# A change to a kernel

A Trainium2 kernel in raw Bass. Each change is traced through the code before it is run; then its result is given, and at the end why.

## The inputs

From the reference program:

~~~python
D_MODEL = 1024
BATCH = 1
SEQ = 256
DEPTH = 2
N_MIXERS = 4
D_FF = 2816
NORM_EPS = 1e-6
GN_EPS = 1e-5
ROPE_THETA = 10000.0
Q_BLOCK = 128
NEG_INF = -1e30
A_HEADS = 16
A_HEAD_DIM = 64
A_PATTERNS = ((128, 1), (512, 4), (2048, 16))
A_GROUPS = len(A_PATTERNS)
A_WIDTH = A_GROUPS * A_HEADS * A_HEAD_DIM
B_HEADS = 16
B_NOPE = 64
B_ROPE = 32
B_QK = B_NOPE + B_ROPE
B_VDIM = 64
B_Q_RANK = 384
B_KV_RANK = 256
C_HEADS = 8
C_KDIM = 128
C_VDIM = 256
C_CHUNK = 128
D_WIDTH = 1024
D_BLOCKS = 4
D_BLOCK = D_WIDTH // D_BLOCKS
D_CONV = 4
LRU_C = 8.0
f32 = jnp.float32
CTX_LEN = 256
GRID_W = 64
MLP_HIDDEN = 4 * D_MODEL
N_MOD = 6
NEG_INF_2 = -1e30
ATTN_HEADS = 16
ATTN_KV_HEADS = 4
ATTN_GROUP = ATTN_HEADS // ATTN_KV_HEADS
HEAD_DIM = D_MODEL // ATTN_HEADS
WINDOW = 128
ATTN_BLOCK = 128
ROPE_BASE = 10000.0
ROPE_AXIS_DIM = HEAD_DIM // 2
ROPE_FREQS = ROPE_AXIS_DIM // 2
GLA_HEADS = 4
GLA_KEY_DIM = D_MODEL // 2
GLA_VAL_DIM = D_MODEL
GLA_DK = GLA_KEY_DIM // GLA_HEADS
def setup_inputs(seed=0):
    out = dict(first_inputs(seed))
    for name, value in second_inputs(seed + 1).items():
        if name != "x":
            out[name + "_2"] = value
    return out
def setup_inputs(seed=0):
    import zlib
    import numpy as np
    out = dict(_drawn_inputs(seed))
    spreads = {}
    factors = {'a_q_gain': 5.801,
     'a_k_gain': 6.342,
     'b_q_a_gain': 6.968,
     'b_kv_a_gain': 3.906,
     'b_q_gain': 7.056,
     'b_k_gain': 6.516,
     'g_pre_mix_2': 5.454,
     'g_post_mix_2': 28.539,
     'g_pre_mlp_2': 23.847,
     'g_post_mlp_2': 31.843,
     'attn_sink_2': 8.0,
     'gla_gate_bias_2': 4.216,
     'gla_g_norm_2': 56.04}
    for name, (base, spread) in spreads.items():
        noise = np.random.default_rng([zlib.crc32(name.encode()), seed]).standard_normal(out[name].shape)
        drawn = base * np.exp(spread * noise) if base else spread * noise
        out[name] = jnp.asarray(drawn.astype(out[name].dtype))
    for name, factor in factors.items():
        out[name] = (out[name] * factor).astype(out[name].dtype)
    return out
~~~

## The kernel

This version passes the check below. Parts that the changes do not touch are left out, as marked.

~~~python
import math
import numpy as np
import concourse.bass as bass
import concourse.mybir as mybir
from concourse.alu_op_type import AluOpType as ALU
F32 = mybir.dt.float32
F32R = mybir.dt.float32r
I32 = mybir.dt.int32
ACT = mybir.ActivationFunctionType
AX = mybir.AxisListType.X
D = 1024
KT = 8
# ... lines 13 to 16 left out
NW = 3
# ... lines 18 to 27 left out
AX_C = 1664
# ... lines 29 to 37 left out
    for tb in range(2):
# ... lines 39 to 46 left out
        at = MASK_B + (0 if tb == 0 else 128)
# ... lines 48 to 52 left out
    for tb in range(2):
# ... lines 54 to 66 left out
    for at, half in ((0, 32), (32, 16)):
# ... lines 68 to 76 left out
        self.handle, self.step, self.n, self.at = handle, step, 0, {}
        self.fresh = set()
    def up(self, key):
        assert key not in self.fresh, key
        self.fresh.add(key)
        self.n += self.step
        self.at[key] = self.n
        return self.handle, self.step
    def name(self, key):
        self.at[key] = self.n
class Idle:
    def then_inc(self, handle, step):
        return self
# ... lines 90 to 96 left out
    def wait_ge(self, signal, key):
        if self.counting:
            return
        value = signal.at[key]
        if self.past.get(signal, 0) < value:
            self.past[signal] = value
            self.e.wait_ge(signal.handle, value)
# ... lines 104 to 110 left out
class Program:
# ... lines 112 to 117 left out
        self.lin, self.turned, self.summed, self.spread = s["lin"], s["turned"], s["summed"], s["spread"]
        self.scored, self.weighed, self.modded, self.gla_mm = s["scored"], s["weighed"], s["modded"], s["gla_mm"]
        self.hi, self.r_act, self.xh, self.hh, self.silu = s["hi"], s["r_act"], s["xh"], s["hh"], s["silu"]
        self.sq_act, self.evac, self.expd, self.a_step, self.y_act = s["sq_act"], s["evac"], s["expd"], s["a_step"], s["y_act"]
        self.lo, self.r_dve, self.col, self.xl, self.mean = s["lo"], s["r_dve"], s["col"], s["xl"], s["mean"]
        self.diag, self.rstd_, self.gated_, self.prod, self.res = s["diag"], s["rstd"], s["gated"], s["prod"], s["res"]
        self.maxed, self.rotated, self.emptied, self.o_done = s["maxed"], s["rotated"], s["emptied"], s["o_done"]
        self.v_step, self.y_dve, self.mod = s["v_step"], s["y_dve"], s["mod"]
        self.ones, self.sq, self.powd, self.mul, self.hl = s["ones"], s["sq"], s["powd"], s["mul"], s["hl"]
        self.p_step, self.norm, self.res_pool = s["p_step"], s["norm"], s["res_pool"]
# ... lines 128 to 143 left out
    def place(self):
        nc = self.nc
        at = (nc.sbuf_base + 63) // 64 * 64
# ... lines 147 to 149 left out
        def take(n):
            nonlocal at
            here = at
# ... lines 153 to 158 stand in the diff
        self.XHB = sb("XH", [128, 4096], F32R, x_at)[:].rearrange("p (h k t) -> p h k t", h=2, k=KT)
        self.XLB = sb("XL", [128, 4096], F32R, x_at + 16384)[:].rearrange("p (h k t) -> p h k t", h=2, k=KT)
        self.XH = [self.XHB[:, h] for h in range(2)]
        self.XL = [self.XLB[:, h] for h in range(2)]
# ... lines 163 to 173 left out
        self.rstd_at = at
        self.rstd = f("rstd", 512)[:]
        self.cst_at = at
# ... lines 177 to 197 left out
        self.PS = nc.alloc_psum_tensor("PS", [128, 8, 512], F32)
        I = self.CST
        self.ident = I[:, IDENT:IDENT + 128]
        self.phase_views()
    def phase_views(self):
        v, H, X0, X1 = self.view, self.h_at, self.x_at, self.x_at + 16384
# ... lines 204 to 232 left out
        self.gK = v(H, 1024, [128, 2048]).rearrange("p (h t) -> p h t", h=4)
        self.gV = v(H, 3072, [128, 4096]).rearrange("p (b d) -> p b d", b=4)
        self.gG = v(H, 7168, [128, 2048]).rearrange("p (b d) -> p b d", b=2)
        self.gO = v(H, 9216, [128, 2048]).rearrange("p (b d) -> p b d", b=2)
# ... lines 237 to 248 stand in the diff
        self.gnr = v(U, 1280, [128, 256])
        self.gAT = [v(U, 1536 + 256 * e, [128, 256]) for e in range(2)]
        self.gS = [[v(U, 2048 + 256 * (4 * e + i), [128, 256]) for i in range(4)] for e in range(2)]
# ... lines 252 to 255 left out
        self.Y = v(H, 8192, [128, 4096]).rearrange("p (h k t) -> p h k t", h=2, k=KT)
# ... lines 257 to 263 left out
        self.bank, self.bank_of = [[] for _ in range(8)], {}
# ... lines 265 to 326 left out
        at = [c for c, (src, nk, nn, tag) in enumerate(self.stream) if tag == "grid"][0]
        gla = [c for c, (src, nk, nn, tag) in enumerate(self.stream) if tag == "gla"][0]
# ... lines 329 to 341 left out
    def pe_chunk(self, src, nk, nn, tag=""):
        c = len(self.stream)
        self.stream.append((src, nk, nn, tag))
        view = lambda t: t[:, 0:nk * nn].rearrange("p (k n) -> p k n", k=nk)
        if tag == "mod":
            return c, view(self.raw[c % NRAW]), None
        self.parted.append(c)
        return c, view(self.WH[(len(self.parted) - 1) % NW]), view(self.WL[c % NRAW])
    def act_begin(self, n=1, held=0):
        act = self.act
        for i in range(n):
            self.act_begun += 1
            while self.act_split < len(self.parted) and self.parted[self.act_split] < self.act_begun + AHEAD - (held if i + 1 == n else 0):
                q = self.act_split
                j = self.parted[q]
                _, nk, nn, _ = self.stream[j]
                act.wait_ge(self.raws[j % NRAW], j)
                if q >= NW:
                    act.wait_ge(self.lin, self.parted[q - NW])
                act.e.activation(self.WH[q % NW][:, 0:nk * nn], self.raw[j % NRAW][:, 0:nk * nn], ACT.Copy).then_inc(*self.hi.up(j))
                self.act_split += 1
    def dve_begin(self, n=1, held=0):
        dve = self.dve
        for i in range(n):
            self.dve_begun += 1
            while self.dve_split < len(self.parted) and self.parted[self.dve_split] < self.dve_begun + AHEAD - (held if i + 1 == n else 0):
                q = self.dve_split
                j = self.parted[q]
                _, nk, nn, _ = self.stream[j]
                dve.wait_ge(self.hi, j)
                wh = self.WH[q % NW][:, 0:nk * nn]
                dve.e.tensor_tensor(self.WL[j % NRAW][:, 0:nk * nn], self.raw[j % NRAW][:, 0:nk * nn], wh.bitcast(F32), ALU.subtract).then_inc(*self.lo.up(j))
                self.dve_split += 1
    def pe_bank(self, b):
        for signal, key in self.bank[b]:
            self.pe.wait_ge(signal, key)
    def empties(self, banks, *by):
        for b in banks:
            self.bank[b] = by
    def mm(self, out, l, r, start, stop, skip=False):
        return self.pe.e.matmul(out, l, r, start=start, stop=stop, skip_group_check=skip)
    def mm3(self, out, l, r, start, stop):
        (lh, ll), (rh, rl) = l, r
        self.mm(out, lh, rh, start, False)
        self.mm(out, lh, rl, False, False)
        return self.mm(out, ll, rh, False, stop)
    def tr(self, out, i, n=128):
        return self.pe.e.transpose(out, i, self.ident if n == 128 else self.CST[0:n, IDENT:IDENT + n])
    def x_of(self, tag, h):
        return lambda kt: (self.XH[h][:, kt, :], self.XL[h][:, kt, :], [(self.xl, (tag, kt))])
# ... lines 392 to 401 left out
    def pe_linear(self, src, x, b0, T, name, tag="", mid=None):
        pe = self.pe
        K, nn = src.shape
        nb, nk_all = nn // 128, K // 128
        step = 4 if nn > 256 else 8
        for k0 in range(0, nk_all, step):
            nk = min(step, nk_all - k0)
            c, wh, wl = self.pe_chunk(src[k0 * 128:(k0 + nk) * 128, :], nk, nn, tag)
            for b in range(nb):
                out = self.PS[:, b0 + b, 0:T]
                if T == 512:
                    out = self.PS[:, b0 + b, :].rearrange("p (h t) -> p h t", h=2)
                for k in range(nk):
                    kt = k0 + k
                    xh, xl, ready = x(kt)
                    pe.wait_ge(self.lo, c)
                    for signal, key in ready:
                        pe.wait_ge(signal, key)
                    if kt == 0:
                        self.pe_bank(b0 + b)
                    o = slice(b * 128, b * 128 + 128)
                    m = self.mm3(out, (wh[:, k, o], wl[:, k, o]), (xh, xl), kt == 0, kt == nk_all - 1)
            m.then_inc(*self.lin.up(c))
            if mid and k0 + 2 * step >= nk_all and k0 + step < nk_all:
                mid()
        self.lin.name(name)
    def pe_tokens(self, src, tag, h, b, at, name, wtag=""):
        pe = self.pe
        K, nn = src.shape
        c, wh, wl = self.pe_chunk(src, K // 128, nn, wtag)
        for tb in range(2):
            xs = slice(tb * 128, tb * 128 + 128)
# ... lines 434 to 444 left out
        for tb in range(2):
# ... lines 446 to 455 left out
        for tb in range(2):
# ... lines 457 to 465 left out
        for tb in range(2):
# ... lines 467 to 480 left out
    def dve_spread(self, tag, h, b):
        dve, ps, dg, rs = self.dve, self.PS[:, b, 256:512], self.std[:, 256 * h:256 * h + 256], self.rstd[:, 256 * h:256 * h + 256]
        for tb in range(2):
# ... lines 484 to 534 left out
    def start_sp(self):
        sp, A = self.sp, self.A
        by_tokens = lambda a: a.rearrange("(b p) d -> p b d", p=128)
# ... lines 538 to 596 left out
        dve, at = self.dve, 0
# ... lines 598 to 631 left out
        up = lambda key: self.v_step.up(key)
# ... lines 633 to 696 left out
        H = self.hidden(256, lambda kt: (tag, kt // 4))
# ... lines 698 to 730 left out
        nxt, slot, at = self.FEEDS[s]
# ... lines 732 to 745 left out
    def swiglu_dve(self, s):
        dve, tag, PS = self.dve, f"f{s}", self.PS
        three = lambda t: t.rearrange("p (b t) -> p b t", t=256)
        rs = self.rstd[:, 256:512].unsqueeze(1)
# ... lines 750 to 770 left out
        nxt, slot, at = self.FEEDS[s]
# ... lines 772 to 781 left out
    def swiglu_pool(self, s):
        pool, tag = self.pool, f"f{s}"
        three = lambda t: t.rearrange("p (b t) -> p b t", t=256)
        rs = self.rstd[:, 256:512].unsqueeze(1)
# ... lines 786 to 826 left out
    def prenorm_dve(self, tag, h, l, sub, XF, free):
        dve = self.dve
        gain, bias = self.MA[:, l, 2 * sub, :, 1 - h], self.MOD[:, l, 24 * sub:24 * sub + 8, 1 - h]
        rs = self.rstd[:, 256 * h:256 * h + 256]
# ... lines 831 to 841 left out
    def modulation_pe(self):
        pe, PS = self.pe, self.PS
# ... lines 844 to 851 left out
        before = None
        for l in range(2):
            w = self.A["w_mod_2"][l]
            for n in range(12):
                for k0 in (0, 4):
                    c, wr, _ = self.pe_chunk(w[k0 * 128:k0 * 128 + 512, n * 512:n * 512 + 512], 4, 512, "mod")
# ... lines 858 to 907 left out
        before = None
# ... lines 909 to 962 left out
        pe, PS = self.pe, self.PS
# ... lines 964 to 1052 left out
        act, PS = self.act, self.PS
# ... lines 1054 to 1112 left out
    def dilated_dve(self):
        dve, PS = self.dve, self.PS
        ss, rs = self.small[:, 16:24], self.small[:, 24:32]
# ... lines 1116 to 1188 left out
    def dilated_pool(self):
        pool = self.pool
        ss, rs = self.small[:, 16:24], self.small[:, 24:32]
        XR, QR = [self.TMP[:, 512 * i:512 * i + 512] for i in range(2)], [self.TMP[:, 1024 + 512 * i:1536 + 512 * i] for i in range(2)]
        f = lambda t: t.rearrange("p (b h d) -> p b h d", b=2, h=4)
        two = lambda t: t.rearrange("p (b h) -> p b h", b=2)
        tr = lambda a: self.TR[:, a:a + 2].unsqueeze(2).to_broadcast([128, 2, 4])
        emptied = None
# ... lines 1197 to 1205 left out
                pool.e.tensor_tensor(two(ss), two(ss), tr(6), ALU.mult).then_inc(*self.p_step.up(key("ss")))
# ... lines 1207 to 1231 left out
        pe, PS = self.pe, self.PS
# ... lines 1233 to 1244 left out
        for _ in range(FILL_LATENTS):
# ... lines 1246 to 1254 left out
        def up(src, kt0, nk, nn, b0, name):
            c, wh, wl = self.pe_chunk(src, nk, nn)
            for tb in range(2):
                xs = slice(tb * 128, tb * 128 + 128)
                for k in range(nk):
                    pe.wait_ge(self.lo, c)
                    pe.wait_ge(self.xl, ("latc", kt0 + k))
                    if k == 0:
                        self.pe_bank(b0 + tb)
                    m = self.mm3(PS[:, b0 + tb, 0:nn], (self.bCH[:, kt0 + k, xs], self.bCL[:, kt0 + k, xs]), (wh[:, k, :], wl[:, k, :]), k == 0, k == nk - 1)
            m.then_inc(*self.lin.up(c))
            self.lin.name(name)
# ... lines 1267 to 1332 left out
    def latent_act(self):
        act, PS, sm, CQ = self.act, self.PS, self.small, self.bCQ
        ss, sskr = sm[:, 16:20], sm[:, 24:26]
# ... lines 1336 to 1347 left out
        junk = self.bT[0]
        before = (self.evac, ("lat", "in", 2))
        for tb in range(2):
# ... lines 1351 to 1354 left out
        for tb in range(2):
# ... lines 1356 to 1358 left out
        for _ in range(FILL_LATENTS):
# ... lines 1360 to 1418 left out
    def latent_dve(self):
        dve, PS, sm, CQ = self.dve, self.PS, self.small, self.bCQ
        rs, sskr = sm[:, 20:24], sm[:, 24:26]
# ... lines 1422 to 1433 left out
        for tb in range(2):
# ... lines 1435 to 1437 left out
        for _ in range(FILL_LATENTS):
# ... lines 1439 to 1527 left out
    def latent_pool(self):
        pool, sm, CQ = self.pool, self.small, self.bCQ
        ss, rs = sm[:, 16:20], sm[:, 20:24]
# ... lines 1531 to 1570 left out
    def pe_halves(self, src, tags, out, hooks, name, tag=""):
# ... lines 1572 to 1574 left out
        for h in (1, 0):
            for b in range(4):
                bank, at = out(h, b)
                for kt in range(KT):
                    c, wh, wl = blocks[kt // 4]
# ... lines 1580 to 1596 left out
    def to_y_act(self, key, half, h, p, lin, first, last, free=()):
# ... lines 1598 to 1609 left out
    def to_y_dve(self, key, half, h, p, lin, before):
        dve = self.dve
        y, _ = self.y_of(half, h)
# ... lines 1613 to 1618 left out
    def gated_dve(self, tag, h, q, l, sub, rms, y):
        dve = self.dve
        Y, g, rs = self.Y[:, h], self.MA[:, l, 2 * sub + 1, :, 1 - h], self.rstd[:, 256 * h:256 * h + 256]
# ... lines 1622 to 1631 left out
    def gated_pool(self, tag, h, q, l, sub, rms, y):
        pool = self.pool
        Y4, R = self.Y[:, h, 4 * q:4 * q + 4, :], self.R[:, h, 4 * q:4 * q + 4, :]
        g, rs = self.MA[:, l, 2 * sub + 1, 4 * q:4 * q + 4, 1 - h], self.rstd[:, 256 * h:256 * h + 256]
# ... lines 1636 to 1639 left out
        pool.e.tensor_tensor(Y4, Y4, rs.unsqueeze(1).to_broadcast([128, 4, 256]), ALU.mult).then_inc(*self.p_step.up((tag, "gate", 1)))
        pool.wait_ge(self.p_step, (tag, "gate", 1))
        pool.e.tensor_tensor(Y4, Y4, g.unsqueeze(2).to_broadcast([128, 4, 256]), ALU.mult).then_inc(*self.p_step.up((tag, "gate", 2)))
# ... lines 1643 to 1688 left out
    def pe_halves_of(self, src, xs, tags, out, hooks, name):
# ... lines 1690 to 1692 left out
        for h in (1, 0):
            for b in range(4):
                bank, at = out(h, b)
                for kt in range(KT):
                    c, wh, wl = blocks[kt // 4]
                    xh, xl, ready = xs(kt)
# ... lines 1699 to 1735 left out
        PS = self.PS
# ... lines 1737 to 1798 left out
        PS = self.PS
# ... lines 1800 to 1817 left out
    def mlp_pe(self, l):
        w_in, w_out = self.A["w_mlp_in_2"][l], self.A["w_mlp_out_2"][l]
        T = 256 if l else 512
        per, nb = 4096 // T, 1024 // T
        xs = self.x_of("glan1", 1) if l else self.x_both(("gridn1", "gridn0"))
# ... lines 1823 to 1844 left out
    def mlp_act(self, l):
        act = self.act
        T = 256 if l else 512
# ... lines 1848 to 1903 left out
    def mlp_pool(self, l):
        pool = self.pool
        T = 256 if l else 512
# ... lines 1907 to 1933 left out
    def grid_pe(self):
        pe, PS, TMP = self.pe, self.PS, self.TMP
# ... lines 1936 to 1939 left out
        def proj(n, b0):
            c, wh, wl = self.pe_chunk(w_qkv[:, 256 * n:256 * n + 256], 8, 256, "grid")
            for tb in range(4):
                h, o = tb // 2, tb % 2
                xs = slice(o * 128, o * 128 + 128)
# ... lines 1945 to 2031 left out
        for _ in queries(0):
# ... lines 2033 to 2049 left out
    def grid_act(self):
        act, PS, TMP = self.act, self.PS, self.TMP
# ... lines 2052 to 2066 left out
        for h in range(2):
            act.e.activation(self.cV[:, 2 * h:2 * h + 2, :].rearrange("p b c -> p (b c)"), PS[:, 2 + h, :], ACT.Copy).then_inc(*self.evac.up(("grid", "in", 5, h)))
        self.act_begin()
        def queries(g):
# ... lines 2071 to 2081 left out
            act.e.activation(qf[s][:, 0:2, :].rearrange("p b n -> p (b n)"), PS[:, 0, :], ACT.Copy).then_inc(*self.evac.up(("grid", "in", g, 0)))
            act.wait_ge(self.p_step, ("grid", "turn", g - 1 if g else 4, 1))
            act.e.activation(xr, PS[:, 1, :], ACT.Copy).then_inc(*self.evac.up(("grid", "in", g, 1)))
# ... lines 2085 to 2087 left out
            for pair in range(2):
                act.wait_ge(self.turned, ("grid", "q", g, pair))
                if g > 1:
                    act.wait_ge(self.weighed, ("grid", g - 2, 15))
                act.e.activation(self.cQT[s][:, pair, :], PS[:, self.bank_of["grid", "q", g, pair], :], ACT.Copy).then_inc(*self.evac.up(("grid", "q", g, pair)))
        def score(g, i):
# ... lines 2094 to 2098 left out
            act.e.activation(self.cSM[u][:, 0:n + 1], self.cSM[u][:, 0:n + 1], ACT.Exp, bias=nm[:, u:u + 1], scale=0.125, accum_out=dens[seg][:, 4 * o + hd:4 * o + hd + 1]).then_inc(*self.expd.up(("grid", g, i)))
        def turn_p(g, i):
# ... lines 2101 to 2104 left out
            if (g, i) > (0, 1):
                act.wait_ge(self.weighed, ("grid", g, i - 2) if i > 1 else ("grid", g - 1, i + 14))
            act.e.activation(self.cPT[0][:, 0:n * 128], PS[:, self.bank_of["grid", "p", g, i], 0:n * 128], ACT.Copy).then_inc(*self.evac.up(("grid", "p", g, i)))
        for _ in queries(0):
# ... lines 2109 to 2123 left out
    def grid_dve(self):
        dve, PS = self.dve, self.PS
# ... lines 2126 to 2133 left out
        for g in range(4):
            dve.wait_ge(self.turned, ("grid", "k", g))
            dve.e.tensor_copy(self.cKT[:, g, :], PS[:, 4 + g % 2, :]).then_inc(*self.emptied.up(("grid", "k", g)))
# ... lines 2137 to 2151 left out
        def turn_p(g, i):
# ... lines 2153 to 2156 left out
            if (g, i) > (0, 1):
                dve.wait_ge(self.weighed, ("grid", g, i - 2) if i > 1 else ("grid", g - 1, i + 14))
            dve.e.tensor_copy(self.cPT[1][:, 0:n * 128], PS[:, self.bank_of["grid", "p", g, i], 0:n * 128]).then_inc(*self.emptied.up(("grid", "p", g, i)))
        def pv(g, i):
# ... lines 2161 to 2163 left out
            dve.wait_ge(self.weighed, ("grid", g, i))
# ... lines 2165 to 2170 left out
            t.then_inc(*self.o_done.up(("grid", g, seg)))
# ... lines 2172 to 2185 left out
    def grid_pool(self):
# ... lines 2187 to 2195 left out
        for n in (4, 0, 1, 2, 3):
# ... lines 2197 to 2202 left out
            for b in range(2):
# ... lines 2204 to 2209 left out
                pool.e.tensor_tensor(x[:, b], x[:, b], C[:, b].unsqueeze(1).to_broadcast([128, 4, 64]), ALU.mult).then_inc(*self.p_step.up(("grid", "cos", n, b)))
# ... lines 2211 to 2215 left out
    def gla_sp(self):
        sp, A = self.sp, self.A
        wd = self.gWD.rearrange("p (k e r) -> p k e r", e=2, k=KT)
        sp.wait_ge(self.o_done, ("grid", 3, 1))
# ... lines 2220 to 2222 left out
        for d in range(2):
            sp.e.dma_start(wd[:, :, d, :], A["gla_w_gate_down_2"][0, d].rearrange("(k p) r -> p k r", p=128)).then_inc(*self.ld_gate.up(("down", d)))
# ... lines 2225 to 2227 left out
        sp.e.dma_start(self.gnr, A["gla_g_norm_2"][0].partition_broadcast(128)).then_inc(*self.ld_gate.up("gate"))
    def gla_pe(self):
        pe, PS = self.pe, self.PS
        w, w_o = self.A["gla_w_in_2"][0], self.A["gla_w_o_2"][0]
        tags = {1: "mlp0n1", 0: "mlp0n0"}
# ... lines 2233 to 2248 stand in the diff
                pe.wait_ge(self.lo, c)
                for tb in tbs:
                    h, xs = tb // 2, slice(tb % 2 * 128, tb % 2 * 128 + 128)
                    for k in range(4):
                        kt = k0 + k
                        if kt == 0:
                            self.pe_bank(b0 + tb)
                        m = self.mm3(PS[:, b0 + tb, :], (self.XH[h][:, kt, xs], self.XL[h][:, kt, xs]), (wh[:, k, :], wl[:, k, :]), kt == 0, kt == 7)
# ... lines 2257 to 2286 stand in the diff
            pe.wait_ge(self.v_step, ("gla", "ki", h, d))
            self.pe_bank(b)
            for tb in range(2):
                o = slice(tb * 128, tb * 128 + 128)
                self.mm(PS[:, b, o], self.gki[d][:, o], gqd[:, o], True, True).then_inc(*self.scored.up(("gla", h, d, tb)))
            self.empties([b], (self.emptied, ("gla", "at", h, d)))
            cols = slice(h * 256, h * 256 + 256)
            pe.wait_ge(self.evac, ("gla", "ke", h, d))
            for i in range(4):
                ub = 4 + (4 * d + i) % 2
                U = PS[:, ub, 0:256]
                self.pe_bank(ub)
                pe.wait_ge(self.evac, ("gla", "v", 1))
                if i == 0:
                    for c in range(2):
                        m = self.mm(U, self.gKE[d][:, c, :], self.gV[:, c, cols], c == 0, c == 1)
                else:
                    c = i - 1 if d == 0 else 4 - i
                    rows = slice(64 * (c % 2), 64 * (c % 2) + 64)
# ... lines 2306 to 2316 stand in the diff
                for c in range(2):
# ... lines 2318 to 2338 stand in the diff
        a = 128 + 4 * (2 * (h % 2) + d)
        return self.small[:, a:a + 4]
    def gla_x(self, h):
        i = min(h, 1)
        return self.gA[i], self.gN[i], self.gB[i], self.gX[i]
    def gla_act(self):
        act, PS = self.act, self.PS
        lat = lambda v: v[:, 256:512].rearrange("p (c t) -> p c t", t=64)
# ... lines 2347 to 2364 stand in the diff
                    for e in range(2):
# ... lines 2366 to 2372 stand in the diff
            act.wait_ge(self.a_step, ("gla", "exp", h))
            act.e.activation(a, a, ACT.Ln, bias=1.0).then_inc(*self.a_step.up(("gla", "ln", h)))
            yield
# ... lines 2376 to 2384 left out
            B, xs = [b[:, 0, :], g[:, 1, :]], [g[:, 0, :], X]
            for d in range(2):
# ... lines 2387 to 2389 left out
                else:
                    act.wait_ge(self.p_step, ("gla", "x", h, 1))
                act.e.activation(xs[d], xs[d], ACT.Exp, scale=1 / 16).then_inc(*self.a_step.up(("gla", "ke", h, d)))
# ... lines 2393 to 2414 stand in the diff
                act.wait_ge(self.gla_mm, ("state", h - 1, d, 3))
            act.e.activation(self.gKE[d].rearrange("p b d -> p (b d)"), PS[:, 2 + d, :], ACT.Copy).then_inc(*self.evac.up(("gla", "ke", h, d)))
# ... lines 2417 to 2438 stand in the diff
    def gla_dve(self):
        dve, PS = self.dve, self.PS
        lat = lambda v: v[:, 256:512].rearrange("p (c t) -> p c t", t=64)
        rs = self.small[:, 178:180]
        TRI = self.TRI.rearrange("p (e t) -> p e t", e=2)
        self.dve_begin(2, 1)
# ... lines 2445 to 2457 stand in the diff
            yield
            dve.wait_ge(self.a_step, ("gla", "ln", h))
            dve.wait_ge(self.v_step, ("gla", "least", h, 1))
            dve.e.tensor_tensor(g, g, a, ALU.subtract).then_inc(*self.v_step.up(("gla", "log", h)))
            yield
            dve.wait_ge(self.v_step, ("gla", "log", h))
            dve.wait_ge(self.ld_masks, "gla")
            for d in range(2):
                dve.e.tensor_tensor_scan(b[:, d, :], self.CST[:, 0:512], g[:, d, :], 0.0, ALU.mult, ALU.add).then_inc(*self.v_step.up(("gla", "scan", h, d)))
            yield
            g0, g1, b1 = g[:, 0, :], g[:, 1, :], b[:, 1, :]
            bc1 = lat(b1)[:, :, 63:64].to_broadcast([128, 4, 64])
            dve.wait_ge(self.v_step, ("gla", "scan", h, 1))
            dve.e.tensor_scalar(g0[:, 0:256], b[:, 0, 0:256], -1.0, b[:, 0, 255:256], ALU.mult, ALU.add).then_inc(*self.v_step.up(("gla", "x", h)))
            dve.e.tensor_tensor(g1[:, 256:512], g1[:, 256:512], b1[:, 256:512], ALU.subtract).then_inc(*self.v_step.up(("gla", "back", h)))
            dve.wait_ge(self.v_step, ("gla", "back", h))
            dve.e.tensor_tensor(lat(g1), lat(g1), bc1, ALU.add).then_inc(*self.v_step.up(("gla", "tail", h)))
            yield
            yield
            for d in range(2):
                dve.wait_ge(self.a_step, ("gla", "ki", h, d))
                dve.wait_ge(self.evac, ("gla", "k"))
# ... lines 2480 to 2497 stand in the diff
            dve.wait_ge(self.p_step, ("gla", "blank", 1))
# ... lines 2499 to 2505 stand in the diff
                U = PS[:, 4 + (4 * d + i) % 2, 0:256]
                dve.wait_ge(self.gla_mm, ("state", h, d, i))
                if i == 0:
                    t = dve.e.tensor_copy(self.gS[d][0], U)
                else:
                    c = i - 1 if d == 0 else 4 - i
                    dve.wait_ge(self.a_step, ("gla", "dec", h, d))
                    dve.wait_ge(self.v_step, ("gla", "state", h, d, i - 1))
                    t = dve.e.scalar_tensor_tensor(self.gS[d][i], self.gS[d][i - 1], dec[:, c:c + 1], U, ALU.mult, ALU.add)
                t.then_inc(*self.v_step.up(("gla", "state", h, d, i)))
                if i < 3:
                    next(ahead, None)
# ... lines 2518 to 2526 stand in the diff
                chunks(h, d, ahead)
            for _ in ahead:
                pass
# ... lines 2530 to 2532 left out
    def gla_pool(self):
        pool = self.pool
        lat = lambda v: v[:, 256:512].rearrange("p (c t) -> p c t", t=64)
        ss, rs = self.small[:, 176:178], self.small[:, 178:180]
# ... lines 2537 to 2541 left out
        def gates(h):
            a, g, b, X = self.gla_x(h)
            g0, g1, b1 = g[:, 0, :], g[:, 1, :], b[:, 1, :]
            bc = [lat(b[:, d, :])[:, :, 63:64].to_broadcast([128, 4, 64]) for d in range(2)]
            pool.wait_ge(self.v_step, ("gla", "scan", h, 1))
            pool.e.tensor_tensor(lat(g0), bc[0], lat(b[:, 0, :]), ALU.subtract).then_inc(*self.p_step.up(("gla", "x", h, 0)))
            pool.e.tensor_tensor(X[:, 0:256], b1[:, 0:256], g1[:, 0:256], ALU.subtract)
            pool.wait_ge(self.v_step, ("gla", "tail", h))
            pool.e.tensor_tensor(lat(X), bc[1], lat(g1), ALU.subtract).then_inc(*self.p_step.up(("gla", "x", h, 1)))
            yield
            xs = [g0, X]
            for d in range(2):
                pool.wait_ge(self.a_step, ("gla", "ke", h, d))
# ... lines 2555 to 2582 stand in the diff
                    pool.wait_ge(self.o_done, ("gla", h - 1, tb))
                pool.e.tensor_scalar(rs[:, tb:tb + 1], ss[:, tb:tb + 1], 1.0 / 256, EPS, ALU.mult, ALU.add).then_inc(*self.p_step.up(("gla", "mean", h, tb)))
                pool.wait_ge(self.p_step, ("gla", "mean", h, tb))
                pool.e.tensor_tensor(rs[:, tb:tb + 1], rs[:, tb:tb + 1], self.MH[:, 0:1], ALU.pow).then_inc(*self.norm.up(("gla", h, tb)))
# ... lines 2587 to 2597 left out
    def finish_act(self):
        act = self.act
        for q in range(2):
            act.wait_ge(self.turned, ("end", q, 0))
            act.e.activation(self.stage[1][:, 0, q * 512:q * 512 + 512], self.PS[:, q, :], ACT.Copy).then_inc(*self.evac.up(("end", q)))
    def finish_dve(self):
        dve = self.dve
        for q in range(2):
            dve.wait_ge(self.turned, ("end", q, 1))
            dve.e.tensor_copy(self.stage[1][:, 1, q * 512:q * 512 + 512], self.PS[:, 2 + q, :]).then_inc(*self.emptied.up(("end", q)))
    def finish_sp(self):
        sp = self.sp
        out = self.out[0].rearrange("(b p) d -> b p d", p=128)
        for q in range(2):
            for tb in range(2):
                sp.wait_ge(self.emptied if tb else self.evac, ("end", q))
# ... lines 2614 to 2638 left out
~~~

## The check

Each version is built for the chip and then run in the instruction-level simulator with its race detector on. The run must end, and the outputs must be finite and agree with the reference within bounds. A version can fail by a data race, a semaphore race, a deadlock, NaN or inf, wrong values, a read of memory that it has not written, or a refusal by the build. The simulator fills memory that was never written with NaN and refuses most reads of bytes that still belong to an earlier tile.

## Change 1, to the kernel above

~~~diff
--- before.py
+++ after.py
@@ -153,6 +153,7 @@
             at += (n + 31) // 32 * 32
             return here
         f = lambda name, words, dt=F32: sb(name, [128, words], dt, take(words * 4))
+        self.r_at = at
         self.R = f("R", 2 * 2048)[:].rearrange("p (h k t) -> p h k t", h=2, k=KT)
         x_at = take(4 * 8192)
         self.x_at = x_at
@@ -237,12 +238,13 @@
         self.gD = v(H, 11264, [32, 512])
         X, U = self.x_at, self.tmp_at
         two = lambda base, at: v(base, at, [128, 1024]).rearrange("p (e t) -> p e t", e=2)
-        self.gA, self.gN, self.gB = [[two(H, 9216), two(X, 0)], [two(H, 10240), two(X, 1024)], [two(U, 2048), two(X, 2048)]]
-        self.gX = [v(U, 3072, [128, 512]), v(X, 3072, [128, 512])]
-        self.gqd = [two(X, 3584).rearrange("p e (i t) -> p e i t", i=2)[:, :, i] for i in range(2)]
-        self.gki = [v(X, 4608 + 256 * e, [128, 256]) for e in range(2)]
-        self.gke = [v(X, 5120 + 512 * e, [128, 512]) for e in range(2)]
-        self.gKE = [v(X, 6144 + 512 * e, [128, 512]).rearrange("p (b d) -> p b d", b=4) for e in range(2)]
+        RC = self.r_at
+        self.gA, self.gN, self.gB = [[two(H, 9216), two(X, 0)], [two(H, 10240), two(X, 1024)], [two(U, 2048), two(RC, 1024)]]
+        self.gX = [v(U, 3072, [128, 512]), v(self.cst_at, 768, [128, 512])]
+        self.gqd = [two(RC, 0).rearrange("p e (i t) -> p e i t", i=2)[:, :, i] for i in range(2)]
+        self.gki = [v(self.cst_at, at, [128, 256]) for at in (1280, AX_C)]
+        self.gke = [[v(*at, [128, 512]) for at in ((H, 7680), (H, 8704))]] + 3 * [[v(X, 5120 + 512 * e, [128, 512]) for e in range(2)]]
+        self.gKE = [v(*at, [128, 512]).rearrange("p (b d) -> p b d", b=4) for at in ((self.rstd_at, 0), (H, 11776))]
         self.GDH, self.GDL = [v(self.rstd_at, 256 * i, [128, 256], F32R).rearrange("p (k e r) -> p k e r", e=2, k=KT) for i in range(2)]
         self.gWD = v(U, 0, [128, 256])
         self.gUP = v(U, 256, [32, 1024]).rearrange("p (e n) -> p e n", e=2)
@@ -2233,16 +2235,16 @@
         TRI = self.TRI
         self.pe_halves(w[:, 512:1024], tags, lambda h, b: (b, 256 * h), self.rest_mlp, ("gla", "k"), "gla")
         self.empties(range(4), (self.evac, ("gla", "k")))
-        self.pe_linear(w[:, 0:512], self.x_of("mlp0n1", 1), 4, 256, ("gla", "q"), "gla")
-        self.empties(range(4, 8), (self.evac, ("gla", "q")))
         pe.wait_ge(self.v_step, ("gla", "down"))
-        self.pe_bank(1)
+        self.pe_bank(7)
         for k in range(KT):
             xh, xl, _ = self.x_both(("mlp0n1", "mlp0n0"))(k)
             lhs = [t[:, k].rearrange("p e r -> p (e r)") for t in (self.GDH, self.GDL)]
-            m = self.mm3(PS[0:32, 1, :].rearrange("p (h t) -> p h t", h=2), lhs, (xh, xl), k == 0, k == KT - 1)
+            m = self.mm3(PS[0:32, 7, :].rearrange("p (h t) -> p h t", h=2), lhs, (xh, xl), k == 0, k == KT - 1)
         m.then_inc(*self.gla_mm.up("down"))
-        self.empties([1], (self.emptied, ("gla", "down")))
+        self.empties([7], (self.emptied, ("gla", "down")))
+        self.pe_linear(w[:, 0:512], self.x_of("mlp0n1", 1), 4, 256, ("gla", "q"), "gla")
+        self.empties(range(4, 8), (self.evac, ("gla", "q")))
         def by_tokens(c0, b0, tbs, name):
             for k0 in (0, 4):
                 c, wh, wl = self.pe_chunk(w[k0 * 128:k0 * 128 + 512, c0:c0 + 512], 4, 512, "gla")
@@ -2257,30 +2259,41 @@
                 m.then_inc(*self.lin.up(c))
             self.lin.name(name)
         def gates(h):
-            for d in range(2):
-                z = d if h else 4 + d
+            for z in range(2):
+                d = z
                 pe.wait_ge(self.emptied, ("gla", "down"))
                 pe.wait_ge(self.ld_gate, "gate")
                 self.pe_bank(z)
                 self.mm(PS[:, z, :], self.gUP[:, d, h * 128:h * 128 + 128], self.gD, True, True).then_inc(*self.gla_mm.up(("gates", h, d)))
                 self.empties([z], (self.v_step, ("gla", "least", h, d)))
+        gates(0)
         for n in range(2):
             by_tokens(1024 + 512 * n, 4 * n, (2, 3, 0, 1), ("gla", "v", n))
-            if n == 0:
-                gates(0)
             self.empties(range(4 * n, 4 * n + 4), (self.evac, ("gla", "v", n)))
-        for n in range(2):
-            by_tokens(2048 + 512 * n, 2 * n - 2, (2, 3), ("gla", "g", n))
-            self.empties([2 * n, 2 * n + 1], (self.evac, ("gla", "g", n)))
+        def out_gate(h):
+            c, wh, wl = self.pe_chunk(w[:, 2048 + 256 * h:2304 + 256 * h], 8, 256, "gla")
+            for tb in range(2):
+                xs = slice(tb * 128, tb * 128 + 128)
+                for k in range(KT):
+                    pe.wait_ge(self.lo, c)
+                    if tb == k == 0:
+                        self.pe_bank(7)
+                    m = self.mm3(PS[:, 7, 256 * tb:256 * tb + 256], (self.XH[1][:, k, xs], self.XL[1][:, k, xs]), (wh[:, k, :], wl[:, k, :]), k == 0, k == KT - 1)
+                    if k % 2:
+                        if tb and k == 7:
+                            m.then_inc(*self.lin.up(c))
+                            self.lin.name(("gla", "g", h))
+                            self.empties([7], (self.evac, ("gla", "g", h)))
+                        yield
         def turn_keys(h, d):
             b = 2 + d
             pe.wait_ge(self.p_step, ("gla", "ke", h, d))
             self.pe_bank(b)
             for tb in range(4):
-                m = self.tr(PS[:, b, tb * 128:tb * 128 + 128], self.gke[d][:, tb * 128:tb * 128 + 128])
+                m = self.tr(PS[:, b, tb * 128:tb * 128 + 128], self.gke[h][d][:, tb * 128:tb * 128 + 128])
             m.then_inc(*self.turned.up(("gla", h, d)))
             self.empties([b], (self.evac, ("gla", "ke", h, d)))
-        def chunks(h, d):
+        def chunks(h, d, fill):
             gqd = self.gqd[h % 2][:, d]
             b = 2 + d
             pe.wait_ge(self.p_step, ("gla", "qd", h, d))
@@ -2306,11 +2319,14 @@
                     m = self.mm(U, self.gKE[d][rows, 2 + c // 2, :], self.gV[rows, 2 + c // 2, cols], True, True)
                 m.then_inc(*self.gla_mm.up(("state", h, d, i)))
                 self.empties([ub], (self.v_step, ("gla", "state", h, d, i)))
+                if i == 1:
+                    next(fill)
         def result(h):
             for tb in range(2):
-                b = 6 + tb
-                o = PS[:, b, 0:256]
-                self.pe_bank(b)
+                at = 256 * tb
+                o = PS[:, 6, at:at + 256]
+                if tb == 0:
+                    self.pe_bank(6)
                 for d in range(2):
                     pe.wait_ge(self.emptied, ("gla", "at", h, d))
                     self.mm(o, self.gAT[d][:, tb * 128:tb * 128 + 128], self.gV[:, 2 + tb, h * 256:h * 256 + 256], d == 0, False, True)
@@ -2318,21 +2334,29 @@
                     for d in range(2):
                         i = 2 * tb + c if d == 0 else 3 - 2 * tb - c
                         pe.wait_ge(self.v_step, ("gla", "state", h, d, 3))
-                        m = self.mm(PS[64 * c:64 * c + 64, b, 0:256], self.gqd[h % 2][:, d, tb * 128 + 64 * c:tb * 128 + 64 * c + 64], self.gS[d][i], False, d == 1 and c == 1, True)
-                m.then_inc(*self.weighed.up(("gla", h, tb)))
-                self.empties([b], (self.o_done, ("gla", h, tb)))
+                        m = self.mm(PS[64 * c:64 * c + 64, 6, at:at + 256], self.gqd[h % 2][:, d, tb * 128 + 64 * c:tb * 128 + 64 * c + 64], self.gS[d][i], False, d == 1 and c == 1, True)
+            m.then_inc(*self.weighed.up(("gla", h)))
+            self.empties([6], (self.o_done, ("gla", h, 1)))
         for h in range(4):
             if h == 0:
                 for d in range(2):
                     turn_keys(0, d)
             if h < 3:
                 gates(h + 1)
+            fill = out_gate(h)
+            next(fill)
             for d in range(2):
-                chunks(h, d)
+                next(fill)
+                chunks(h, d, fill)
+            for _ in range(2):
+                next(fill)
             if h < 3:
                 for d in range(2):
                     turn_keys(h + 1, d)
+            next(fill)
             result(h)
+            for _ in fill:
+                pass
         self.turn_o_pe("glao", self.gO, (self.o_done, ("gla", 3, 1)), 1)
         self.last_product_pe("gla", w_o, self.x_of("glao", 1), True, True)
     def gla_dec(self, h, d):
@@ -2347,18 +2371,18 @@
         ss = self.small[:, 176:178]
         self.act_begin(2, 1)
         self.rest_act("mlp0", 0, 1)
-        act.wait_ge(self.lin, ("gla", "k"))
         act.wait_ge(self.xl, ("mlp0n0", 7))
-        act.e.activation(self.gK, PS[:, 0:4, :], ACT.Copy).then_inc(*self.evac.up(("gla", "k")))
         act.wait_ge(self.ld_gate, "gate")
         act.e.activation(self.GDH, self.gWD.rearrange("p (k e r) -> p k e r", e=2, k=KT), ACT.Copy).then_inc(*self.a_step.up(("gla", "down")))
+        act.wait_ge(self.lin, ("gla", "k"))
+        act.e.activation(self.gK, PS[:, 0:4, :], ACT.Copy).then_inc(*self.evac.up(("gla", "k")))
         self.act_begin(2)
         act.wait_ge(self.lin, ("gla", "q"))
         act.e.activation(self.gQ, PS[:, 4:8, 0:256], ACT.Copy, scale=128 ** -0.5).then_inc(*self.evac.up(("gla", "q")))
         def gates(h):
             a, g, b, X = self.gla_x(h)
             for d in range(2):
-                z = d if h else 4 + d
+                z = d
                 bias = self.COL[:, 213 + 4 * d + h:214 + 4 * d + h]
                 act.wait_ge(self.gla_mm, ("gates", h, d))
                 if h > 1:
@@ -2366,7 +2390,7 @@
                         act.wait_ge(self.p_step, ("gla", "qd", h - 1, e))
                         act.wait_ge(self.v_step, ("gla", "ki", h - 1, e))
                 elif h:
-                    act.wait_ge(self.lin, ("gla", "g", 1))
+                    act.wait_ge(self.lin, ("gla", "v", 1))
                 act.e.activation(a[:, d, :], PS[:, z, :], ACT.Abs, bias=bias).then_inc(*self.a_step.up(("gla", "abs", h, d)))
             act.wait_ge(self.a_step, ("gla", "abs", h, 1))
             act.e.activation(a, a, ACT.Exp, scale=-1.0).then_inc(*self.a_step.up(("gla", "exp", h)))
@@ -2393,22 +2417,21 @@
                 act.e.activation(a[:, d, 0:256], B[d][:, 256:512], ACT.Exp, scale=1 / 16).then_inc(*self.a_step.up(("gla", "qd", h, d)))
                 act.e.activation(a[:, d, 256:512], B[d][:, 256:512], ACT.Exp, scale=-1 / 16).then_inc(*self.a_step.up(("gla", "ki", h, d)))
             yield
-        ahead = None
-        for n in range(2):
-            self.act_begin(2)
-            if n == 0:
-                ahead = gates(0)
-                next(ahead)
-            act.wait_ge(self.lin, ("gla", "v", n))
-            act.e.activation(self.gV[:, :, 512 * n:512 * n + 512], PS[:, 4 * n:4 * n + 4, :], ACT.Copy).then_inc(*self.evac.up(("gla", "v", n)))
+        values = lambda n: act.e.activation(self.gV[:, :, 512 * n:512 * n + 512], PS[:, 4 * n:4 * n + 4, :], ACT.Copy).then_inc(*self.evac.up(("gla", "v", n)))
+        ahead = gates(0)
+        self.act_begin()
         next(ahead)
-        for n in range(2):
-            self.act_begin(2)
-            next(ahead)
-            act.wait_ge(self.lin, ("gla", "g", n))
-            act.e.activation(self.gG[:, :, 512 * n:512 * n + 512], PS[:, 2 * n:2 * n + 2, :], ACT.Silu).then_inc(*self.evac.up(("gla", "g", n)))
+        next(ahead)
+        next(ahead)
+        self.act_begin()
+        act.wait_ge(self.lin, ("gla", "v", 0))
+        values(0)
+        self.act_begin()
         for _ in ahead:
             pass
+        self.act_begin()
+        act.wait_ge(self.lin, ("gla", "v", 1))
+        values(1)
         def turn_keys(h, d):
             act.wait_ge(self.turned, ("gla", h, d))
             if h:
@@ -2417,22 +2440,25 @@
         def result(h):
             junk = self.std[:, 0:256]
             for tb in range(2):
-                act.wait_ge(self.weighed, ("gla", h, tb))
+                act.wait_ge(self.weighed, ("gla", h))
                 if h or tb:
                     act.wait_ge(self.sq_act, ("gla head", h, 0) if tb else ("gla head", h - 1, 1))
                 if h:
                     act.wait_ge(self.norm, ("gla", h - 1, tb))
-                act.e.activation(junk, PS[:, 6 + tb, 0:256], ACT.Square, accum_out=ss[:, tb:tb + 1]).then_inc(*self.sq_act.up(("gla head", h, tb)))
+                act.e.activation(junk, PS[:, 6, 256 * tb:256 * tb + 256], ACT.Square, accum_out=ss[:, tb:tb + 1]).then_inc(*self.sq_act.up(("gla head", h, tb)))
         for h in range(4):
             if h == 0:
                 for d in range(2):
                     turn_keys(0, d)
+            self.act_begin()
             ahead = gates(h + 1) if h < 3 else iter(())
             for _ in ahead:
                 pass
             if h < 3:
                 for d in range(2):
                     turn_keys(h + 1, d)
+            act.wait_ge(self.lin, ("gla", "g", h))
+            act.e.activation(self.gG[:, :, h * 256:h * 256 + 256], PS[:, 7, :].rearrange("p (b d) -> p b d", b=2), ACT.Silu).then_inc(*self.evac.up(("gla", "g", h)))
             result(h)
         self.turn_o_act("glao", 1)
         self.last_product_act("gla", True, 1, 0, 2, True, [])
@@ -2445,13 +2471,14 @@
         self.rest_dve("mlp0", False, 0, 1)
         dve.wait_ge(self.a_step, ("gla", "down"))
         dve.e.tensor_tensor(self.GDL, self.gWD.rearrange("p (k e r) -> p k e r", e=2, k=KT), self.GDH.bitcast(F32), ALU.subtract).then_inc(*self.v_step.up(("gla", "down")))
-        self.dve_begin(2)
+        self.dve_begin()
         dve.wait_ge(self.gla_mm, "down")
-        dve.e.tensor_copy(self.gD, PS[0:32, 1, :]).then_inc(*self.emptied.up(("gla", "down")))
+        dve.e.tensor_copy(self.gD, PS[0:32, 7, :]).then_inc(*self.emptied.up(("gla", "down")))
+        self.dve_begin()
         def gates(h):
             a, g, b, X = self.gla_x(h)
             for d in range(2):
-                z = d if h else 4 + d
+                z = d
                 bias = self.COL[:, 213 + 4 * d + h:214 + 4 * d + h]
                 dve.wait_ge(self.a_step, ("gla", "abs", h, d))
                 dve.e.tensor_scalar(g[:, d, :], PS[:, z, :], bias, 0.0, ALU.add, ALU.min).then_inc(*self.v_step.up(("gla", "least", h, d)))
@@ -2480,18 +2507,16 @@
                 if h:
                     dve.wait_ge(self.scored, ("gla", h - 1, d, 1))
                 dve.e.tensor_tensor(self.gki[d], self.gK[:, h, 256:512], a[:, d, 256:512], ALU.mult).then_inc(*self.v_step.up(("gla", "ki", h, d)))
-        ahead = None
-        for n in range(2):
-            self.dve_begin(2)
-            if n == 0:
-                ahead = gates(0)
-                next(ahead)
+        ahead = gates(0)
+        self.dve_begin()
+        for _ in range(3):
+            next(ahead)
+        self.dve_begin()
         next(ahead)
-        for n in range(2):
-            self.dve_begin(2)
-            next(ahead)
+        self.dve_begin()
         for _ in ahead:
             pass
+        self.dve_begin()
         def chunks(h, d, ahead):
             dec = self.gla_dec(h, d)
             dve.wait_ge(self.ld_masks, "gla")
@@ -2499,7 +2524,7 @@
             for tb in range(2):
                 dve.wait_ge(self.scored, ("gla", h, d, 1))
                 if h:
-                    dve.wait_ge(self.weighed, ("gla", h - 1, 1))
+                    dve.wait_ge(self.weighed, ("gla", h - 1))
                 t = dve.e.copy_predicated(self.gAT[d][:, tb * 128:tb * 128 + 128], TRI[:, d, :], PS[:, 2 + d, tb * 128:tb * 128 + 128])
             t.then_inc(*self.emptied.up(("gla", "at", h, d)))
             for i in range(4):
@@ -2518,9 +2543,10 @@
         def result(h):
             for tb in range(2):
                 dve.wait_ge(self.norm, ("gla", h, tb))
-                dve.wait_ge(self.p_step, ("gla", "gate", 1, 1))
-                dve.e.scalar_tensor_tensor(self.gO[:, tb, h * 256:h * 256 + 256], PS[:, 6 + tb, 0:256], rs[:, tb:tb + 1], self.gG[:, tb, h * 256:h * 256 + 256], ALU.mult, ALU.mult).then_inc(*self.o_done.up(("gla", h, tb)))
+                dve.wait_ge(self.p_step, ("gla", "gate", h))
+                dve.e.scalar_tensor_tensor(self.gO[:, tb, h * 256:h * 256 + 256], PS[:, 6, 256 * tb:256 * tb + 256], rs[:, tb:tb + 1], self.gG[:, tb, h * 256:h * 256 + 256], ALU.mult, ALU.mult).then_inc(*self.o_done.up(("gla", h, tb)))
         for h in range(4):
+            self.dve_begin()
             ahead = gates(h + 1) if h < 3 else iter(())
             next(ahead, None)
             for d in range(2):
@@ -2555,28 +2581,22 @@
                 pool.wait_ge(self.evac, ("gla", "k"))
                 if h:
                     pool.wait_ge(self.turned, ("gla", h - 1, d))
-                else:
-                    pool.wait_ge(self.lin, ("gla", "g", 1))
-                pool.e.tensor_tensor(self.gke[d], self.gK[:, h, :], xs[d], ALU.mult).then_inc(*self.p_step.up(("gla", "ke", h, d)))
+                pool.e.tensor_tensor(self.gke[h][d], self.gK[:, h, :], xs[d], ALU.mult).then_inc(*self.p_step.up(("gla", "ke", h, d)))
                 pool.wait_ge(self.a_step, ("gla", "qd", h, d))
                 pool.wait_ge(self.evac, ("gla", "q"))
                 if h > 1:
-                    pool.wait_ge(self.weighed, ("gla", h - 2, 1))
+                    pool.wait_ge(self.weighed, ("gla", h - 2))
                 pool.e.tensor_tensor(self.gqd[h % 2][:, d], self.gQ[:, h, :], a[:, d, 0:256], ALU.mult).then_inc(*self.p_step.up(("gla", "qd", h, d)))
-        ahead = gates(0)
-        next(ahead)
+        for _ in gates(0):
+            pass
         pool.wait_ge(self.ld_gate, "gate")
-        for n in range(2):
-            pool.wait_ge(self.evac, ("gla", "g", n))
-            for tb in range(2):
-                v = self.gG[:, tb, 512 * n:512 * n + 512].rearrange("p (h d) -> p h d", h=2)
-                pool.e.tensor_tensor(v, v, self.gnr.unsqueeze(1).to_broadcast([128, 2, 256]), ALU.mult).then_inc(*self.p_step.up(("gla", "gate", n, tb)))
-        for _ in ahead:
-            pass
         for h in range(4):
             if h < 3:
                 for _ in gates(h + 1):
                     pass
+            pool.wait_ge(self.evac, ("gla", "g", h))
+            v = self.gG[:, :, h * 256:h * 256 + 256]
+            pool.e.tensor_tensor(v, v, self.gnr.unsqueeze(1).to_broadcast([128, 2, 256]), ALU.mult).then_inc(*self.p_step.up(("gla", "gate", h)))
             for tb in range(2):
                 pool.wait_ge(self.sq_act, ("gla head", h, tb))
                 if h:
~~~

### Trace

1. The hunks in order.
 - `r_at`: records the base of R.
 - `phase_views`: moves gB[1] and gqd into R, gX[1] and gki into CST, gke[0] into H, gKE into rstd and H.
 - `gla_pe` start: "down" goes to bank 7 and ahead of "q".
 - `gla_pe` middle: gates(0) in banks 0 and 1 before "v"; a generator `out_gate(h)` in bank 7, one chunk per head; `chunks` takes `fill`.
 - `result`: both token blocks share bank 6; one `weighed` key per head.
 - `gla_act`, `gla_dve`, `gla_pool`: begins rearranged, per-head Silu and gain, bank 6 halves read.

2. Lifetimes of X. XH is words 0..4095 of X and XL is 4096..8191, half 1 being 2048..4095 and 6144..8191. `out_gate` reads XH[1] and XL[1] through all heads. Does any view lie there? gA[1] is 0..1023, gN[1] 1024..2047, gke[1..3] 5120..6143: all half 0. Half 0 is last read by `by_tokens` for "v". gA[1] waits `act.wait_ge(self.lin, ("gla", "v", 1))`, and gke[1] waits `turned ("gla", 0, d)`, issued on PE after both "v" calls. Closed.

3. Lifetimes elsewhere. gqd is R words 0..1023 and gB[1] 1024..2047, both inside R[0] (2048 words); ACT passes `xl ("mlp0n0", 7)` first, and the printed last product is half 1. gke[0] at H 7680..8191 and 8704..9215 is gG columns 512..1023, heads 2 and 3. The Silu for head 2 waits `lin ("gla","g",2)`, while gke[0] was last read by turn_keys(0), already waited for. gKE[0] covers GDH and GDL; its first write waits `turned` of head 0, after the "down" matmuls on PE, which complete in program order. gKE[1] at H 11776 starts where gD (11264 + 512) ends. CST 768..1279, 1280..1535 and 1664..1919 depend on left-out constants and loads; the grid table at AX_C has its last printed use in the grid phase.

4. "down" before "q": could DVE and PE block? With K the first "k" chunk, chunks run K, K+1 ("k"), K+2, K+3 ("q"), K+4..K+7 ("v"), K+8..K+11 ("g"). AHEAD is left out. The bank-7 part of "q" waits for `emptied ("gla","down")`, which DVE issues after `self.dve_begin()` with begun K+3. At AHEAD 2 that splits through K+4, whose WH slot needs lin(K+1): already reachable. At 3 it would need lin(K+2), which needs the evacuation. The printed lines do not settle AHEAD; 2 also fits the per-head begin in step 6. No cycle is shown.

5. gates(0) and "v". PE banks 0 and 1 wait evac "k", then "v" 0 waits `least` of head 0; DVE's `least` waits `a_step abs`, so both readers are covered. ACT makes three `next(ahead)` calls. The old code made four before exhaustion, so at least four yields exist, and the last printed one follows the "ki" exponentials. If the left-out segment asks only for the scan, DVE's three nexts supply it. ACT's next begin then splits K+7, needing lin(K+4), which is free of ACT. DVE's tail follows hi(K+7). Begins total 12 against 12 chunks on both engines. Nothing printed blocks.

6. The `fill` count. `out_gate` yields on odd k: 4 per tb, 8 in all. Calls per head: 1 at the start, per d one plus one at i == 1 (4), then 2, then 1: 8. lin and `empties([7], ...)` occur before the eighth yield, thus before `result`. The next head's pe_bank(7) waits the Silu; head 0's waits evac "v" 1. At head 1, ACT's begin at AHEAD 2 needs lin of g0, finished before result(0). Closed.

7. Accumulation in bank 6. tb = 0 opens with d == 0 start, adds one intra and four inter products, and is complete before tb = 1 starts. The Trainium skill's PSUM page says a first_mm clears bits over the bank and quadrants, not data, so tb = 0's numbers survive. In bank 7, tb = 0's eight k likewise finish before tb = 1's k == 0. Values hold.

8. Readers of bank 6. `weighed ("gla", h)` now follows both blocks, so PE is not writing when ACT starts. For head 0, ACT runs Square on `PS[:, 6, 0:256]`, sq_act(h,0), then Square on `PS[:, 6, 256:512]`, sq_act(h,1). Pool on sq_act(h,0) alone issues mean, then pow, giving norm(h,0). DVE then waits `norm ("gla", h, 0)` and `p_step ("gla","gate",h)` and reads `PS[:, 6, 0:256]`. Does anything make DVE wait for sq_act(h,1) before that? The gate key comes from Pool after evac "g" h, which precedes ACT's result(h). norm(h,0) comes before Pool's wait on sq_act(h,1), as tb is the loop variable. No line orders ACT's second Square against DVE's first product.

9. What that means. The columns differ, but bank 6 and all four quadrants are the same. The Trainium skill's PSUM page states that ScalarE and VectorE accesses to one bank × quadrant at once raise PSUM_COLLISION, reads against reads and disjoint columns included. The old code used banks 6 and 7 for the two blocks, so this pair never met. Both engines start from sq_act(h,0): ACT streams 256 columns while Pool does two tiny operations, so overlap is plausible. It recurs for heads 1 to 3, middle and last alike, since no wait changes with h.

10. Reuse of bank 6. The next head's PE write waits o_done(h,1), after norm(h,1), after both Squares. That side closes.

11. Weighing. The unordered ACT and DVE accesses to bank 6 are the one printed fault, present on every head. What remains uncertain is whether the detector counts two reads of one bank; AHEAD and the CST contents are lesser doubts. The forecast is a bank conflict, reported as a data race.

Verdict before the run: it fails with a data race (chance of passing: 36 in 100).

### Result

The version failed with a data race.

~~~text
PsumBankConflict: PSUM bank conflict (core 0): DVE READ(PS) and the earlier Activation READ(PS) both use PSUM bank 6, partitions 0-31, and nothing orders them: the earlier instruction is Activation instruction #854 and engine DVE is only synchronized with Activation instructions through #853.
Prior Instruction I-19045 : ACT Activation wait:S[sq_act]>=63 out=[dt.float32@std_70_set:[[512, 128], [1, 256]], dt.float32@small_79_set+177:[[512, 128], [1, 1]]] in=[dt.float32@PS_set+3328:[[4096, 128], [1, 256]], 0, 1, 0] func=ActivationFunctionType.Square  update:S[sq_act]++1
Current Instruction I-21869 : DVE TensorScalarPtr wait:S[p_step]>=199 out=[dt.float32@al53_136_set:[[2048, 128], [1, 256]]] in=[dt.float32@PS_set+3072:[[4096, 128], [1, 256]], dt.float32@small_79_set+178:[[512, 128], [1, 1]], dt.float32@al52_135_set:[[2048, 128], [1, 256]]] op0=AluOpType.mult reverse0=False op1=AluOpType.mult reverse1=False apply_transpose=False is_tensor_scalar_addr=False is_scalar_tensor_tensor=True is_tensor_tensor_scan=False negate_second_output=False  update:S[o_done]++1
~~~

## Trying a fix

Steps 8 and 9 found this: `PS_set+3328` is head 0's second Square, Activation #854, and `PS_set+3072` is DVE's first product, both in bank 6; DVE is synchronized only through #853. DVE must wait for the second Square before either product.

~~~diff
--- before.py
+++ after.py
@@ -2545,4 +2545,5 @@
                 dve.wait_ge(self.norm, ("gla", h, tb))
                 dve.wait_ge(self.p_step, ("gla", "gate", h))
+                dve.wait_ge(self.sq_act, ("gla head", h, 1))
                 dve.e.scalar_tensor_tensor(self.gO[:, tb, h * 256:h * 256 + 256], PS[:, 6, 256 * tb:256 * tb + 256], rs[:, tb:tb + 1], self.gG[:, tb, h * 256:h * 256 + 256], ALU.mult, ALU.mult).then_inc(*self.o_done.up(("gla", h, tb)))
         for h in range(4):
~~~

The added wait puts both products of every head after both Squares, so ACT and DVE no longer meet in bank 6. It adds no cycle: the second Square waits for the first Square and for norms of the previous head, never for a product of its own head. The remaining risk is a fault of the later heads or the final product, in the moved views or in the left-out lines, which the stop at head 0 hid. Chance of passing: 77 in 100.

The patched version passed the check.

The run confirms the ordering in the simulator, and no further fault showed on later heads; the patched version was not run on a chip, and the pass does not prove each moved view alone. The patch cures the fault: both Squares of a head precede its products. It keeps the shared bank and gives up the overlap of DVE's first product with ACT's second Square.

## Why change 1 failed

The rule is that two engines may not access one PSUM bank × quadrant unordered, two reads and disjoint columns included; it comes from the Trainium skill's PSUM page and from the message. Before the change the banks `6 + tb` kept the two blocks apart.

On a chip, if the two reads overlap, that page's measurement is `PSUM_COLLISION`, with readers mostly getting wrong data. This kernel on a chip: not run.

The trace in hindsight. The forecast was right. Step 8 decided it by asking what makes DVE wait for the second Square, and step 9 supplied the bank rule.

One remark that the printed lines do not support is in step 3: "the grid table at AX_C has its last printed use in the grid phase". No printed grid line names `AX_C`; the name stands only in `AX_C = 1664` and in the new `gki` line, and the line that gives `grid_pool` its `C` is left out. A false remark is step 9's reason "since no wait changes with h": from head 1 on, ACT also waits for `norm ("gla", h - 1, tb)` and Pool for `o_done ("gla", h - 1, tb)`. Those waits concern the previous head and do not order this pair, so the conclusion that the fault recurs on every head stands.

Steps 3, 4 and 5 rest partly on left-out lines: the CST contents and R[0], AHEAD, and the yields of `gates`. The patched version keeps those placements and that order, and it passed, so the simulator found no fault in them. Step 11's doubt whether two reads count is settled: they do.

To carry over. When a change packs results from two PSUM banks into one, check every pair of engines that reads or writes the halves in a common 32-partition quadrant: a wait that covers only an engine's access to one half does not order its later access to the other half.
